# A change to a kernel

A Trainium2 kernel in Tile. Each change is traced through the code before it is run; then its result is given, and at the end why.

## The inputs

From the reference program:

~~~python
D_MODEL = 2048
BATCH = 1
SEQ = 256
DEPTH = 2
A_WIDTH = D_MODEL // 2
A_HEADS = 8
A_HEAD_DIM = A_WIDTH // A_HEADS
GMLP_CHUNK = 128
B_WIDTH = D_MODEL // 2
B_HEAD_DIM = 128
B_HEADS = B_WIDTH // B_HEAD_DIM
HGRN_CHUNK = 64
C_HEAD_DIM = 128
C_HEADS = D_MODEL // C_HEAD_DIM
ATTN_BLOCK = 128
FFN_HIDDEN = ((8 * D_MODEL // 3 + 255) // 256) * 256
CONV_WIDTH = 3
RMS_EPS = 1e-6
N_AB = (DEPTH + 1) // 2
N_C = DEPTH // 2
AB_IN = 2 * A_WIDTH + 4 * B_WIDTH
C_IN = 4 * D_MODEL + C_HEADS
kernel_name = "hybrid_gmlp_hgrn2_fox_convffn"
_drawn_inputs = setup_inputs
def setup_inputs(seed: int = 0) -> dict:
    key = jax.random.key(seed)
    ks = jax.random.split(key, 20)
    f32 = jnp.float32
    def dense(k, shape, fan_in):
        return jax.random.normal(k, shape, f32) * (fan_in ** -0.5)
    def gain(k, shape):
        return 1.0 + 0.02 * jax.random.normal(k, shape, f32)
    def small(k, shape, s=0.02):
        return s * jax.random.normal(k, shape, f32)
    return {
        "x": jax.random.normal(ks[0], (BATCH, SEQ, D_MODEL), f32),
        "mix_norm": gain(ks[1], (DEPTH, D_MODEL)),
        "ab_w_in": dense(ks[2], (N_AB, D_MODEL, AB_IN), D_MODEL),
        "ab_sp_w": dense(ks[3], (N_AB, A_HEADS, GMLP_CHUNK, GMLP_CHUNK), GMLP_CHUNK),
        "ab_sp_b": small(ks[4], (N_AB, A_HEADS, GMLP_CHUNK)),
        "ab_v_norm": gain(ks[5], (N_AB, A_WIDTH)),
        "hgrn_gamma": small(ks[6], (DEPTH + 1, B_WIDTH)),
        "hgrn_o_norm": gain(ks[7], (N_AB, B_HEAD_DIM)),
        "ab_w_out": dense(ks[8], (N_AB, A_WIDTH + B_WIDTH, D_MODEL), A_WIDTH + B_WIDTH),
        "c_w_in": dense(ks[9], (N_C, D_MODEL, C_IN), D_MODEL),
        "c_b_f": small(ks[10], (N_C, C_HEADS), 0.1),
        "c_q_norm": gain(ks[11], (N_C, C_HEAD_DIM)),
        "c_k_norm": gain(ks[12], (N_C, C_HEAD_DIM)),
        "c_w_out": dense(ks[13], (N_C, D_MODEL, D_MODEL), D_MODEL),
        "ffn_norm": gain(ks[14], (DEPTH, D_MODEL)),
        "ffn_w_up": dense(ks[15], (DEPTH, D_MODEL, 2 * FFN_HIDDEN), D_MODEL),
        "ffn_conv_w": dense(ks[16], (DEPTH, CONV_WIDTH, 2 * FFN_HIDDEN), CONV_WIDTH),
        "ffn_conv_b": small(ks[17], (DEPTH, 2 * FFN_HIDDEN)),
        "ffn_w_down": dense(ks[18], (DEPTH, FFN_HIDDEN, D_MODEL), FFN_HIDDEN),
    }
def setup_inputs(seed=0):
    import zlib
    import numpy as np
    out = dict(_drawn_inputs(seed))
    spreads = {}
    factors = {'ab_sp_b': 5.729,
     'ab_v_norm': 7.688,
     'hgrn_gamma': 8.0,
     'hgrn_o_norm': 5.718,
     'c_b_f': 5.06,
     'c_q_norm': 8.0,
     'c_k_norm': 8.0,
     'ffn_norm': 2.862,
     'ffn_conv_b': 3.042}
    for name, (base, spread) in spreads.items():
        noise = np.random.default_rng([zlib.crc32(name.encode()), seed]).standard_normal(out[name].shape)
        drawn = base * np.exp(spread * noise) if base else spread * noise
        out[name] = __import__('jax').numpy.asarray(drawn.astype(out[name].dtype))
    for name, factor in factors.items():
        out[name] = (out[name] * factor).astype(out[name].dtype)
    return out
~~~

## The kernel

This version passes the check below. Parts that the changes do not touch are left out, as marked.

~~~python
import math
from contextlib import ExitStack
import concourse.bass as bass
import concourse.tile as tile
from concourse import mybir
from concourse._compat import with_exitstack
F32 = mybir.dt.float32
F32R = mybir.dt.float32r
BF16 = mybir.dt.bfloat16
AF = mybir.ActivationFunctionType
ALU = mybir.AluOpType
AX = mybir.AxisListType
P = 128
HP = P // 2
S = 256
D = 2048
KT = D // P
NH = 8
CH = 16
HID = 5632
HT = HID // P
STEPS = ((3, 1), (3, 1), (3, 2), (2, 0))
BLK = 32
LAG = 6
LAST = 7
WAIT = 2
JOIN = 12
HALF = 8
EPS = 1e-6
WARM = 8
TWO = 4
HOLD = {6: "hold", 8: "late"}
HALVED = 8
AHEAD = {4: 4, 6: 6}
PAUSE = (0, 1, 3, 5, 8, 11, 14)
BEHIND = {6: 8, 8: 12}
LANE = 64
LEVELS = (64, 32, 16, 8, 4, 2, 1)
NL = len(LEVELS)
MCOLS = 2 * (NL + 1) * P
C_MIX, C_FFN, C_GAM = 0, 32, 64
C_ON, C_VN, C_QN, C_KN, C_BF = 88, 89, 97, 98, 99
C_CW = 100
C_CB = C_CW + 2 * 3 * 2 * HT
NPP = C_CB + 2 * 2 * HT
K_ID, K_TRI, K_CM, K_REV = 0, 128, 256, 384
NK = K_REV + P
LNEXP = "natural_log_exp_and_others"
TABLE = {AF.Ln: LNEXP, AF.Exp: LNEXP, AF.Sigmoid: "sigmoid_and_others",
         AF.Gelu: "gelu_and_others", AF.Silu: "silu_and_others"}
@with_exitstack
def tile_trunk(ctx: ExitStack, tc: tile.TileContext, x, pp_d, cst_d, mlev_d, msk_d,
               w_v, w_f, w_g, w_i, w_q, w_u, w_abo, w_cf, w_cqkv, w_cg, w_co, w_up, w_dn, spw_d, spb_d, out):
    nc = tc.nc
    V, SC, PE = nc.vector, nc.scalar, nc.tensor
    cp = ctx.enter_context(tc.tile_pool(name="cp", bufs=1))
    wp = ctx.enter_context(tc.tile_pool(name="wp", bufs=4))
    apool = ctx.enter_context(tc.tile_pool(name="ap", bufs=KT))
    tp = ctx.enter_context(tc.tile_pool(name="tp", bufs=2))
    pm = ctx.enter_context(tc.tile_pool(name="pm", bufs=4, space=bass.MemoryType.PSUM))
    count = [0]
    def nm(base):
        count[0] += 1
        return f"{base}_{count[0]}"
    xT = []
    xload = []
    for c0, n in ((0, 1), (1, 1), (2, 1), (3, 1), (4, 2), (6, 2), (8, 4), (12, 4)):
        t = cp.tile([P, n, S], F32, tag=f"x{c0}", name=f"x{c0}")
        xload.append((t, c0, n))
        xT += [t[:, i] for i in range(n)]
    fetch = {c0: (t, x[:, c0:c0 + n, :]) for t, c0, n in xload}
    pp = cp.tile([P, -(-NPP // LANE) * LANE], F32, tag="pp", name="pp")
    cst = cp.tile([P, NK], F32, tag="cst", name="cst")
    ones = cp.tile([P, P], F32, tag="ones", name="ones")
    one1 = cp.tile([P, LANE], F32, tag="one1", name="one1")[:, 0:1]
    first_dma = nc.sync.dma_start(*fetch[0])
    SC.dma_start(pp[:, 0:C_FFN], pp_d[:, 0:C_FFN])
    V.memset(ones, 1.0)
    V.memset(one1, 1.0)
    ident = cst[:, K_ID:K_ID + P]
    order = mybir.DependencyInfo(mybir.DependencyClass.NoSync, mybir.DependencyReason.DATA)
    epoch = {"set": None, "load": None, "ops": []}
    def act(out_, in_, func, **kw):
        name = TABLE.get(func)
        if name is not None and name != epoch["set"]:
            ld = SC.preload_act_table_set(name)
            for o in epoch["ops"]:
                tc.add_manual_dep(ld.ins, o.ins.name, order, reason="table order")
            epoch.update(set=name, load=ld, ops=[ld])
        r = SC.activation(out_, in_, func, **kw)
        if name is not None:
            tc.add_manual_dep(r.ins, epoch["load"].ins.name, order, reason="table order")
            epoch["ops"].append(r)
        return r
    def view(ap, off, *dims):
        return bass.AP(ap.tensor, ap.offset + off, [list(ap.ap[0])] + [list(d) for d in dims])
    def turned(ap):
        return view(ap, 0, (1, 2), (2, P))
    def bank(tag="px"):
        n = nm(tag)
        return small["pool"].tile([P, 512], F32, tag=tag, name=n, bufs=small[tag])
    small = {}
    def small_banks(stack, **tags):
        small.update(pool=stack.enter_context(tc.tile_pool(name=nm("px"), bufs=1, space=bass.MemoryType.PSUM)), **tags)
# ... lines 105 to 119 left out
    def start(g):
        if next(g, g) is not g:
            free.append(g)
    def after(n, g):
        soon.append([n, g])
    def behind(r, what):
        if what in deep:
            tc.add_manual_dep(r.ins, deep[what].ins.name, order, reason="behind what was handed over")
        return r
    def act_in(*args, **kw):
        return behind(act(*args, **kw), "act")
    def copy_in(*args, **kw):
        return behind(SC.activation(*args, **kw), "act")
    def sum_in(*args):
        return behind(V.tensor_tensor(*args), "sub")
    def mm_in(*args, **kw):
        return behind(PE.matmul(*args, **kw), "main")
    def turn_in(*args):
        return behind(PE.transpose(*args), "main")
    warm = pm.tile([P, 512], F32, tag="pm", name="warm")
    for i in range(WARM):
        PE.matmul(warm[:, 0:P], ones, ones, start=True, stop=True)
    def drain():
        while flight or queue or free or soon:
            tick()
    deep = {"pool": None, "turn": 0, "dma": first_dma}
    def in_order(r, key="dma"):
        if key in deep:
            tc.add_manual_dep(r.ins, deep[key].ins.name, order, reason="queue order")
        deep[key] = r
        return r
    def weights(src, n, rows=None, single=None):
# ... lines 152 to 156 left out
        w = pool.tile([P, n], F32, tag="w", name=nm("w"), bufs=nw)
        wh = pool.tile([P, n], F32R, tag="wh", name=nm("wh"), bufs=ns)
        wl = pool.tile([P, n], F32R, tag="wl", name=nm("wl"), bufs=ns)
# ... lines 160 to 181 left out
            deep["sub"] = V.tensor_tensor(wl[:, p], w[:, p], wh[:, p].bitcast(F32), ALU.subtract)
        return wh, wl
    def project(wsrc, acts, chunks=(8, 8), k0=0, run=2, narrow=False):
        ps = pm.tile([P, 512], F32, tag="pm", name=nm("pm"))
# ... lines 186 to 207 left out
        return ps
    def project_tok(wsrc, norm, feed=False, ps=None, part=(0, KT)):
        ps = ps or banks_for()
        k, c = part[0], 2
# ... lines 212 to 240 left out
    def project_two(w2, norm):
        both = [banks_for() for _ in w2]
        for k in range(0, TWO, 2):
            ts = []
            for _ in w2:
                deep["turn"] += 1
                ts.append([wp.tile([P, 1024], dt, tag=tag, name=nm(tag), bufs=n)
# ... lines 248 to 264 left out
                    deep["sub"] = V.tensor_tensor(wl[:, c], w[:, c], wh[:, c].bitcast(F32), ALU.subtract)
# ... lines 266 to 272 left out
    def banks_for():
        return [pm.tile([P, 512], F32, tag="pm", name=nm("pm")) for _ in range(2)]
    def project_four(w4, acts, n, k0=0, shift=0, ps=None, part=None):
        ps = ps or banks_for()
        for k in range(*(part or (0, n)), 2):
# ... lines 278 to 280 left out
            for T in range(2):
                for i in range(2):
                    a = acts[k + i]
                    ah, al = a[:, T * P:(T + 1) * P], a[:, S + T * P:S + (T + 1) * P]
                    h, l = (view(t, i * P, (2 * P, 4), (1, P)) for t in (wh, wl))
                    PE.matmul(ps[T], ah, h, start=k + i == 0, stop=False)
                    PE.matmul(ps[T], ah, l, start=False, stop=False)
                    deep["mm"] = deep["main"] = PE.matmul(ps[T], al, h, start=False, stop=k + i == n - 1)
        return ps
    def project_pair(wa, wb, acts, shift=0):
        pa, pb = banks_for(), banks_for()
        for w4, ps, part in ((wa, pa, (0, JOIN)), (wb, pb, (0, HALF)), (wa, pa, (JOIN, KT)), (wb, pb, (HALF, KT))):
            project_four(w4, acts, KT, shift=shift, ps=ps, part=part)
            if part[1] == KT:
                yield ps
    def output(w, acts, shift=0):
        yield from project_pair(w[0:4], w[4:8], acts, shift)
        for q in (2, 3):
            yield project_four(w[4 * q:4 * q + 4], acts, KT, shift=shift)
    def transposed(src, tmp, dst, queues=None):
        for T in range(2):
            V.transpose(tmp.rearrange("p (b m i t) -> p b m i t", b=4, m=4, t=2)[:, :, :, :, T],
                        src(T).rearrange("p (m b j) -> p b m j", m=4, b=4))
        n = 2 * BLK
        for a in range(4):
            for b in range(4):
                qs = queues or (nc.gpsimd, nc.gpsimd, nc.gpsimd, nc.sync)
                qs[(a + b) % len(qs)].dma_start(dst[BLK * b:BLK * (b + 1), :, a * n:(a + 1) * n],
                                  tmp[BLK * a:BLK * (a + 1), b * 4 * n:(b + 1) * 4 * n]
                                  .rearrange("p (m r) -> p m r", m=4))
    def split(dst, src, gain=None, eng=SC, turn=False):
        if turn:
            h, lo = (dst[:, i * S:(i + 1) * S].rearrange("p (t n) -> p t n", t=2) for i in range(2))
            src = turned(src)
            r = SC.activation(h, src, AF.Copy, scale=1.0 if gain is None else gain)
            if gain is None:
                V.tensor_tensor(lo, src, h.bitcast(F32), ALU.subtract)
            else:
                V.scalar_tensor_tensor(lo, src, gain, h.bitcast(F32), ALU.mult, ALU.subtract)
            return r
        elif gain is None:
            SC.activation(dst[:, 0:S], src, AF.Copy)
            V.tensor_tensor(dst[:, S:2 * S], src, dst[:, 0:S].bitcast(F32), ALU.subtract)
        else:
            if eng is SC:
                r = SC.activation(dst[:, 0:S], src, AF.Copy, scale=gain)
            else:
                r = V.tensor_scalar(dst[:, 0:S], src, gain, None, ALU.mult)
            V.scalar_tensor_tensor(dst[:, S:2 * S], src, gain, dst[:, 0:S].bitcast(F32),
                                   ALU.mult, ALU.subtract)
            return r
    def rsq(dst, src, n):
        tag = "sq" if dst.shape[-1] == S else "rm"
        cols = dst.shape[-1] if dst.shape[-1] == S else LANE // math.prod(dst.shape[1:-1])
        m, t = (tp.tile(list(dst.shape[:-1]) + [max(cols, dst.shape[-1])], F32, tag=tag, name=nm(n_))
                [..., 0:dst.shape[-1]] for n_ in ("rm", "rt"))
        V.tensor_scalar(m, src, 1.0 / n, EPS, ALU.mult, ALU.add)
        act(dst, m, AF.Ln)
        act(dst, dst, AF.Exp, scale=-0.5)
        V.scalar_tensor_tensor(t, dst, -0.5, dst, ALU.mult, ALU.mult)
        V.tensor_tensor(t, t, m, ALU.mult)
        V.scalar_tensor_tensor(dst, t, 1.5, dst, ALU.add, ALU.mult)
    def sumsq(dst, src, sq):
        V.tensor_tensor(sq, src, src, ALU.mult)
        V.tensor_reduce(dst, sq.rearrange("p (h d) -> p h d", d=P), AX.X, ALU.add)
    class Norm:
        def __init__(self, col, turn=False):
            self.col = col
            self.turn = turn
            self.Rt = None
            self.a = [None] * KT
            self.acc = cp.tile([P, S], F32, tag="acc", name=nm("acc"), bufs=2)
            self.n = 0
        def feed_split(self, k, eng=SC):
            a = apool.tile([P, 512], F32R, tag="a", name=nm("a"), bufs=KT)
            r = split(a, xT[k], pp[:, self.col + k:self.col + k + 1], eng, self.turn)
            self.a[k] = a
            return r
        def feed_square(self, k, eng=None):
            if self.n == 0:
                r = SC.activation(self.acc, xT[k], AF.Square)
            else:
                sq = tp.tile([P, S], F32, tag="sq", name=nm("sq"))
                r = SC.activation(sq, xT[k], AF.Square)
            if "mm" not in deep:
                tc.add_manual_dep(r.ins, deep["hold"].ins.name, order, reason="not before")
            if self.n:
                (eng or V).tensor_tensor(self.acc, self.acc, sq, ALU.add)
            self.n += 1
        def feed(self, k):
            behind(self.feed_split(k), "act")
            self.feed_square(k)
        def finish_tok(self):
            p2 = bank()
            for T in range(2):
                lhs = self.acc[:, T * P:(T + 1) * P] if not self.turn else view(self.acc, T, (2, P))
                r = PE.matmul(p2[:, 2 * T:2 * T + 2], lhs, ones[:, 0:2], start=True, stop=True)
                if "mm" in deep:
                    tc.add_manual_dep(r.ins, deep["mm"].ins.name, order, reason="not before")
                yield
            Rt = cp.tile([P, LANE], F32, tag="Rt", name=nm("Rt"), bufs=2)[:, 0:2]
            rsq(Rt, p2[:, 0:4].rearrange("p (t two) -> p t two", two=2)[:, :, 0], D)
            self.Rt = Rt
    def add_four(q, ps, z, tmp, dst, nxt):
        for T in range(2):
            SC.activation(z[:, T], ps[T], AF.Copy)
        transposed(lambda T: z[:, T], tmp, dst)
        def rest():
            for i in range(4):
                m = 4 * q + i
                sum_in(xT[m], xT[m], dst[:, i], ALU.add)
                nxt.feed(m)
                if q < 3 or i % 2:
                    yield
            if q == 3:
                for _ in range(WAIT):
                    yield
                yield from nxt.finish_tok()
        after(LAST if q == 3 else LAG + 2 if q < 2 else LAG, rest())
    def mixer_ab(norm):
        es = ExitStack()
        hp = es.enter_context(tc.tile_pool(name="hp", bufs=1))
        small_banks(es, px=2, levels=2)
        level = [bank("levels") for _ in range(2)]
        dp = es.enter_context(tc.tile_pool(name="da", bufs=1, space=bass.MemoryType.DRAM))
        def big(n, dtype=F32):
            return hp.tile([P, 1024], dtype, tag="big", name=nm(n), bufs=NH)
        room = []
        def quad(n):
            if not room:
                t = big(n, F32R)
                room.extend((t[:, 0:512], t[:, 512:1024]))
            return room.pop(0)
        def keep(n):
            return hp.tile([P, S], F32, tag="keep", name=nm(n), bufs=2 * NH)
        gv = []
        def finish():
            for k in range(KT):
                norm.feed_square(k)
                if k in PAUSE:
                    yield
            yield from norm.finish_tok()
            for T in range(2):
                act(gv[0][:, T], gv[0][:, T], AF.Gelu, scale=norm.Rt[:, T:T + 1])
        both = project_two(w_v, norm)
        for g in range(2):
            if g == 0:
                project_tok(w_v[0], norm, feed=True, ps=both[0], part=(TWO, HALVED))
                queue.append(finish())
            ps = project_tok(w_v[g], norm, feed=g == 0, ps=both[g], part=(TWO if g else HALVED, KT))
            v = hp.tile([P, 2, 512], F32, tag="tok", name=nm("gv"), bufs=2)
            gv.append(v)
# ... lines 433 to 435 left out
            else:
                drain()
                Rt = norm.Rt
                for T in range(2):
                    act(v[:, T], ps[T], AF.Gelu, scale=Rt[:, T:T + 1])
        A = norm.a
        def fetch_late(*args):
            r = SC.dma_start(*args)
            tc.add_manual_dep(r.ins, deep["late"].ins.name, order, reason="queue order")
        fetch_late(cst, cst_d)
        fetch_late(pp[:, C_FFN:C_CW], pp_d[:, C_FFN:C_CW])
        wt = [hp.tile([P, 1024], F32, tag="QK", name=nm("wt"), bufs=2).rearrange("p (h c) -> p h c", h=NH)
              for _ in range(2)]
        fetch_late(wt[0], spw_d)
        fetch_late(wt[1], spb_d.partition_broadcast(P))
        fetch_late(pp[:, C_CW:NPP], pp_d[:, C_CW:NPP])
        msk = hp.tile([P, NL - 1, HP], BF16, tag="msk", name="msk")
        tri = hp.tile([P, 2, HP], F32, tag="tri", name="tri")
        eye = hp.tile([P, HP], F32, tag="eye", name="eye")
        sts = [hp.tile([P, 2, P], F32, tag=f"st{i}", name=f"st{i}") for i in range(4)]
        kst = hp.tile([P, NL * P], F32, tag="E", name="kst", bufs=2)
        fetch_late(kst, msk_d)
        ss = hp.tile([P, LANE], F32, tag="ss", name="ss")
        def values():
            full = kst.rearrange("p (l c) -> p l c", l=NL)
            for g in range(2):
                k = slice(g * HP, (g + 1) * HP)
                behind(V.tensor_copy(msk[k], full[k, 1:, k]), "sub")
            sum_in(eye, ident[:, 0:HP], ident[:, HP:P], ALU.add)
            yield
            behind(V.memset(tri, 0.0), "sub")
            for li in range(1, NL):
                n = LEVELS[li]
                part = view(tri[:, 1], 0, (2 * n, 32 // n), (n - HP, 2), (1, n))
                V.tensor_tensor(part, part, msk[:, li - 1].rearrange("p (b two n) -> p b two n", two=2, n=n), ALU.add)
            yield
            for st in sts:
                behind(V.memset(st, 0.0), "sub")
            yield
            sum_in(wt[0], wt[0], cst[:, K_TRI:K_TRI + P].unsqueeze(1).to_broadcast([P, NH, P]), ALU.mult)
            yield
            for g in range(2):
                for T in range(2):
                    i = (2 * g + T) * 4
                    j = hp.tile([P, 512], F32, tag="smk", name=nm("junk"), bufs=1)
                    sum_in(j, gv[g][:, T], gv[g][:, T], ALU.mult)
                    V.tensor_reduce(ss[:, i:i + 4], j.rearrange("p (h d) -> p h d", d=P), AX.X, ALU.add)
                    yield
            rsq(ss[:, 0:2 * NH], ss[:, 0:2 * NH], P)
            for g in range(2):
                for T in range(2):
# ... lines 487 to 491 left out
        def mix(h):
            ps = bank()
            for c in range(2):
                d0 = (h % 4) * P
                mm_in(ps[:, c * P:(c + 1) * P], gv[h // 4][:, c, d0:d0 + P], wt[0][:, h],
                          start=True, stop=True)
            V.scalar_tensor_tensor(mg[h].rearrange("p (c t) -> p c t", c=2),
                                   ps[:, 0:S].rearrange("p (c t) -> p c t", c=2),
                                   pp[:, C_VN + h:C_VN + h + 1],
                                   wt[1][:, h].unsqueeze(1).to_broadcast([P, 2, P]),
                                   ALU.mult, ALU.add)
        def mixes():
            yield from values()
            for h in range(NH):
                mix(h)
                yield
        after(4, mixes())
        gam = pp[:, C_GAM:C_GAM + 3 * NH]
        gm = hp.tile([P, LANE], F32, tag="gm", name="gm")
# ... lines 511 to 525 left out
        od = dp.tile([NH, P], F32, tag="od", name="od")
        orow = hp.tile([P, NH * P], F32, tag="orow", name="orow")
        ot = hp.tile([P, LANE], F32, tag="ot", name="ot")
# ... lines 529 to 532 left out
        dgc = hp.tile([P, LANE], F32, tag="dgc", name="dgc")[:, 0:2 * NH].rearrange("p (h t) -> p h t", t=2)
        def turn(w4, late=False, use=None):
            ps = project_four(w4, A, KT)
            z = big("z").rearrange("p (t c) -> p t c", t=2)
            for T in range(2):
                SC.activation(z[:, T], ps[T], AF.Copy, scale=Rt[:, T:T + 1])
            if use is not None:
                use(z)
            t = hp.tile([P, 1024], F32, tag="QK", name=nm("turn"), bufs=2) if late else big("turn")
            t = t.rearrange("p (m t) -> p m t", m=4)
            transposed(lambda T: z[:, T], hp.tile([P, 1024], F32, tag="tmp", name=nm("tmp"), bufs=1), t)
            return t
        def natural(z):
            return view(z, 0, (1, 2), (2, P))
        lf, kq, pair = [], [], []
        def gates(h, z):
            l = keep("lf")
            if h % 2 == 0:
                pair[:] = [big("kq").rearrange("p (h s n) -> p h s n", h=2, s=4)]
            t = pair[0][:, h % 2]
            act_in(l.rearrange("p (t n) -> p t n", t=2), natural(z), AF.Sigmoid)
            act_in(t[:, 0:2], natural(z), AF.Sigmoid, scale=-1.0)
            V.tensor_scalar(t[:, 0:2], t[:, 0:2], omlb[:, h:h + 1], None, ALU.mult)
            lf.append(l)
            kq.append(t)
        def four_gates(j, z):
            for i in range(4):
                gates(4 * j + i, z[:, i])
                yield
# ... lines 562 to 564 left out
        def hgrn(h):
# ... lines 566 to 569 left out
            dg = hp.tile([P, 2, HP], F32, tag="dg", name=nm("dg"), bufs=4)
# ... lines 571 to 574 left out
            E = hp.tile([P, NL, 2, P], F32, tag="E", name=nm("E"), bufs=2)
            tot, off = l, 0
            tots = hp.tile([P, S + P], F32, tag="tot", name=nm("tot"), bufs=1)
# ... lines 578 to 614 left out
            s128 = hp.tile([P, 2, P], F32, tag="s128", name=nm("s128"), bufs=2)
# ... lines 616 to 619 left out
            smk = hp.tile([P, NL - 1, HP], F32, tag="smk", name=nm("smk"), bufs=1)
            V.tensor_tensor(smk, level[i][:, HP:NL * HP].rearrange("p (l c) -> p l c", l=NL - 1), msk, ALU.mult)
            own = hp.tile([P, HP], F32, tag="own", name=nm("own"))
# ... lines 623 to 642 left out
            so = hp.tile([P, LANE], F32, tag="so", name=nm("so"), bufs=2)[:, 0:2]
# ... lines 644 to 650 left out
        def queries(j, z):
            while len(kq) < 4 * j + 4:
                yield
            for i in range(4):
                t = kq[4 * j + i]
                copy_in(view(t, 3 * P, (-P, 2), (1, P)), natural(z[:, i]), AF.Copy)
                after((4, 3)[j] * i + 1 - i // 2, hgrn(4 * j + i))
                if i % 2:
                    yield
        keys = [None]
        def of_keys(j):
            def use(z):
                k = keys[0] = hp.tile([P, 2, 512], F32, tag="kt", name=nm("kt"))
                act(k, z, AF.Sigmoid, scale=-1.0)
                V.tensor_tensor(k, k, orow[:, 512 * j:512 * (j + 1)].unsqueeze(1)
                                .to_broadcast([P, 2, 512]), ALU.mult)
            return use
        def of_queries(j):
            def use(z):
                k = keys[0]
                for i in range(4):
                    for T in range(2):
                        kk = k[:, T, i * P:(i + 1) * P]
                        V.scalar_tensor_tensor(kk, kk, 1.0, z[:, T, i * P:(i + 1) * P], ALU.mult, ALU.mult,
                                               accum_out=dgc[:, 4 * j + i, T:T + 1])
            return use
        for j in range(2):
# ... lines 678 to 680 left out
            itok = hp.tile([P, 2, 512], F32, tag="tok", name=nm("itok"), bufs=2)
# ... lines 682 to 684 left out
        def gated(j, ps):
            z = big("zg")
            for T in range(2):
                c = slice(T * 512, (T + 1) * 512)
                act(z[:, c], ps[T], AF.Silu, scale=Rt[:, T:T + 1])
                V.tensor_tensor(z[:, c], z[:, c], itoks[j][:, T], ALU.mult)
            yield
            t = hp.tile([P, 1024], F32, tag="QK", name=nm("turn"), bufs=2).rearrange("p (m t) -> p m t", m=4)
            transposed(lambda T: z[:, T * 512:(T + 1) * 512],
                       hp.tile([P, 1024], F32, tag="tmp", name=nm("tmp"), bufs=1), t)
            for _ in range(LAG):
                yield
            gain = pp[:, C_ON:C_ON + 1]
            for i in range(4):
                y = yB[8 + 4 * j + i] = quad("yb")
                hi, lo = (y[:, c * S:(c + 1) * S].rearrange("p (t u n) -> p t u n", t=2, u=2) for c in range(2))
                copy_in(hi, view(t[:, i], 0, (2, 2), (1, 2), (4, P // 2)), AF.Copy, scale=gain)
                for u in range(2):
                    V.scalar_tensor_tensor(lo[:, :, u], view(t[:, i], u, (2, 2), (4, P // 2)), gain,
                                           hi[:, :, u].bitcast(F32), ALU.mult, ALU.subtract)
                if i % 2:
                    yield
        def spatial(j, z):
# ... lines 708 to 712 left out
            for i in range(4):
# ... lines 714 to 716 left out
                yB[b] = quad("ya")
                split(yB[b], mg[b], turn=True)
                yield
                yield
        for j in range(2):
            after(LAG, spatial(j, turn(w_u[4 * j:4 * j + 4], late=True)))
        for j in range(2):
            start(gated(j, project_four(w_g[4 * j:4 * j + 4], A, KT)))
        nxt = Norm(C_FFN, turn=True)
        for q, ps in enumerate(output(w_abo, yB, NH)):
            z = hp.tile([P, 2, 512], F32, tag="tok", name=nm("zo"), bufs=2)
            tmp = hp.tile([P, 1024], F32, tag="E", name=nm("tmp"), bufs=2)
            dst = hp.tile([P, 1024], F32, tag="QK", name=nm("turn"), bufs=2)
            dst = dst.rearrange("p (m t) -> p m t", m=4)
            add_four(q, ps, z, tmp, dst, nxt)
        es.close()
        return nxt
    def mixer_c(norm):
        es = ExitStack()
        hp = es.enter_context(tc.tile_pool(name="cpool", bufs=1))
        raw = es.enter_context(tc.tile_pool(name="raw", bufs=1))
        dp = es.enter_context(tc.tile_pool(name="dp", bufs=1, space=bass.MemoryType.DRAM))
        A = norm.a
        pa, pb, n = [bank() for _ in range(2)], banks_for(), CH + 512
        def keys_gate(part):
            for k in range(*part):
                if k % 2 == 0:
                    tick()
                if k % 2 == 0:
                    kg = raw.tile([P, 2, n], F32, tag="kg", name=nm("w"), bufs=3)
                w = kg[:, k % 2]
                wh = wp.tile([P, n], F32R, tag="wh", name=nm("wh"), bufs=3)
                wl = wp.tile([P, n], F32R, tag="wl", name=nm("wl"), bufs=3)
                nc.gpsimd.dma_start(w[:, 0:CH], w_cf[:, k * P:k * P + CH])
                nc.sync.dma_start(w[:, CH:n], w_cqkv[CH // 4][:, k * 512:(k + 1) * 512])
                deep["act"] = SC.activation(wh, w, AF.Copy)
                deep["sub"] = V.tensor_tensor(wl, w, wh.bitcast(F32), ALU.subtract)
                a = norm.a[k]
                for T in range(2):
                    ah, al = a[:, T * P:(T + 1) * P], a[:, S + T * P:S + (T + 1) * P]
                    for j, (a_, t) in enumerate(((ah, wh), (ah, wl), (al, wh))):
                        begin, end = k + j == 0, k == KT - 1 and j == 2
                        PE.matmul(pa[T][:, 0:CH + S], a_, t[:, 0:CH + S], start=begin, stop=end)
                        deep["main"] = PE.matmul(pb[T][:, 0:S], a_, t[:, CH + S:n], start=begin, stop=end)
        first = banks_for()
        for part, other in (((0, JOIN), (0, HALF)), ((JOIN, KT), (HALF, KT))):
            project_tok(w_cqkv[0], norm, ps=first, part=part)
            keys_gate(other)
        drain()
        depth[0] = 1
        Rt = norm.Rt
        yB = []
        gq = hp.tile([P, LANE], F32, tag="gq", name="gq")[:, 0:1]
        V.tensor_scalar(gq, pp[:, C_QN:C_QN + 1], float(P) ** -0.5, None, ALU.mult)
        ct = hp.tile([P, 2, 2 * CH], F32, tag="ct", name="ct")[..., 0:CH]
        cb = hp.tile([P, CH * S], F32, tag="big", name="cb").rearrange("p (h s) -> p h s", s=S)
        def rows(to, of):
            behind(V.memset(to[:, 0, 0:1], 0.0), "sub")
            nc.gpsimd.dma_start(to, of)
            yield
        def forget():
            fs = [hp.tile([P, 6 * P], F32, tag="tP", name=nm("f"), bufs=2) for _ in range(2)]
            f, fa, fc, on = (fs[i // 2][0:CH, i % 2 * S:(i % 2 + 1) * S] for i in range(4))
            ft = hp.tile([P, 2, LANE], F32, tag="ft", name="ft")
            V.memset(on, 1.0)
            for T in range(2):
                SC.activation(ft[:, T, 0:CH], pa[T][:, 0:CH], AF.Copy, scale=Rt[:, T:T + 1])
            yield
            yield
            ps = bank()
            for T in range(2):
                turn_in(ps[0:CH, T * P:(T + 1) * P], ft[:, T, 0:CH], ident)
            behind(V.tensor_scalar(f, ps[0:CH, 0:S], pp[0:CH, C_BF:C_BF + 1], None, ALU.add), "sub")
            yield
            copy_in(fa, f, AF.Abs)
            act(fa, fa, AF.Exp, scale=-1.0)
            act(fa, fa, AF.Ln, bias=one1[0:CH])
            yield
            V.scalar_tensor_tensor(f, f, 0.0, fa, ALU.min, ALU.subtract)
            V.tensor_tensor_scan(fc, on, f, 0.0, ALU.mult, ALU.add)
            cd = dp.tile([CH, S], F32, tag="cd", name="cd")
            nc.gpsimd.dma_start(cd, fc)
            for g in range(4):
                c = slice(4 * g, 4 * g + 4)
                after(5 + 8 * g, rows(cb[:, c], cd[c].partition_broadcast(P)))
            yield
            ps = bank()
            for T in range(2):
                turn_in(ps[:, T * CH:(T + 1) * CH], fc[:, T * P:(T + 1) * P], ident[0:CH, 0:CH])
            V.tensor_copy(ct, ps[:, 0:2 * CH].rearrange("p (t c) -> p t c", t=2))
        left = [CH]
        os_ = []
        done = [0] * (CH // 4)
        def attend(h0, q, k, v, o):
            pair = range(h0, h0 + 2)
            while ready[0] < 2 * (h0 // 4 + 1):
                yield
            qks = []
            for h in pair:
                qk = hp.tile([P, 2, S], F32, tag="qk", name=nm("qk"), bufs=2)
                for j, (t, g) in enumerate(((q, gq), (k, pp[:, C_KN:C_KN + 1]))):
                    copy_in(qk[:, j].rearrange("p (t n) -> p t n", t=2), turned(t[:, h % 4]), AF.Copy, scale=g)
                qks.append(qk)
            yield
            scs = []
            for h, qk in zip(pair, qks):
                sp = bank()
                mm_in(sp[:, 0:P], qk[:, 0, 0:P], qk[:, 1, 0:P], start=True, stop=True)
                mm_in(sp[:, P:3 * P], qk[:, 0, P:S], qk[:, 1], start=True, stop=True)
                sc = hp.tile([P, 3, P], F32, tag="sc", name=nm("sc"), bufs=3)
                scf = sc.rearrange("p a b -> p (a b)")
                V.scalar_tensor_tensor(scf[:, 0:P], sp[:, 0:P], ct[:, 0, h:h + 1], cb[:, h, 0:P],
                                       ALU.add, ALU.subtract)
                V.scalar_tensor_tensor(scf[:, P:3 * P], sp[:, P:3 * P], ct[:, 1, h:h + 1], cb[:, h],
                                       ALU.add, ALU.subtract)
                V.tensor_tensor(sc[:, 0::2], sc[:, 0::2], cst[:, K_CM:K_CM + P].unsqueeze(1)
                                .to_broadcast([P, 2, P]), ALU.add)
                mxs = hp.tile([P, LANE], F32, tag="mxs", name=nm("mxs"), bufs=2)[:, 0:2]
                sms = hp.tile([P, LANE], F32, tag="sms", name=nm("sms"), bufs=4)[:, 0:2]
                parts = ((0, P), (P, 3 * P))
                for T, (a, b) in enumerate(parts):
                    V.tensor_reduce(mxs[:, T:T + 1], scf[:, a:b], AX.X, ALU.max, negate=True)
                for T, (a, b) in enumerate(parts):
                    act(scf[:, a:b], scf[:, a:b], AF.Exp, bias=mxs[:, T:T + 1], accum_out=sms[:, T:T + 1])
# ... lines 841 to 847 left out
            yield
            n = 6 * BLK
            tP = hp.tile([P, 6 * P], F32, tag="tP", name=nm("tP"), bufs=2)
            pt = raw.tile([P, 2, CH + 512], F32, tag="kg", name=nm("pt"), bufs=3)
# ... lines 852 to 855 left out
            for a in range(4):
                for b in range(4):
                    qs = (nc.gpsimd, nc.gpsimd, nc.gpsimd, nc.sync)
                    qs[(a + b) % 4].dma_start(pt[BLK * b:BLK * (b + 1), a * n:(a + 1) * n],
                                              tP[BLK * a:BLK * (a + 1), b * n:(b + 1) * n])
            def values():
                for i, h in enumerate(pair):
                    op = bank()
                    v0, v1 = (v[:, T, h % 4 * P:(h % 4 + 1) * P] for T in range(2))
                    mm_in(op[:, 0:S], v0, view(pt, 3 * i * BLK, (BLK, 2), (n, 4), (1, BLK)),
                          start=True, stop=False, skip_group_check=True)
                    PE.matmul(op[:, P:S], v1, view(pt, (3 * i + 2) * BLK, (n, 4), (1, BLK)),
                              start=False, stop=True, skip_group_check=True)
                    SC.activation(o[:, h % 4], op[:, 0:S], AF.Copy)
                    done[h // 4] += 1
                    yield
            after(LAG, values())
        def piece(tag, bufs):
            return hp.tile([P, 1024], F32, tag=tag, name=nm(tag), bufs=bufs).rearrange("p (t c) -> p t c", t=2)
        def flat(t):
            return t.rearrange("p t c -> p (t c)")
        def heads(t):
            return flat(t).rearrange("p (m t) -> p m t", m=4)
        ready = [0]
        def turn(z, t):
            ss = hp.tile([P, 2, LANE // 2], F32, tag="ss", name=nm("ss"), bufs=2)[..., 0:4]
            for T in range(2):
                s = hp.tile([P, 512], F32, tag="junk", name=nm("junk"), bufs=1)
                sumsq(ss[:, T], z[:, T], s)
                yield
            rsq(ss, ss, P)
            for T in range(2):
                z4 = z[:, T].rearrange("p (h d) -> p h d", d=P)
# ... lines 889 to 893 left out
            ready[0] += 1
        for g in range(CH // 4):
            qkv = []
            for j in range(3):
# ... lines 898 to 919 left out
        def gate(q, z, open_):
# ... lines 921 to 936 left out
            def times(i):
                both = turned(heads(t)[:, i])
                sum_in(both, both, os_[q][:, i].rearrange("p (t n) -> p t n", t=2), ALU.mult)
            def high(i):
                if not room:
                    tag, n = ("big", 8) if not yB else ("o", 2)
                    w = hp.tile([P, n * 512], F32R, tag=tag, name=nm("yc"), bufs=1 if n > 2 else CH // 4)
                    room.extend(w[:, c * 512:(c + 1) * 512] for c in range(n))
                y = room.pop(0)
                src = view(heads(t)[:, i], 0, (2, 2), (1, 2), (4, P // 2))
                h, lo = (y[:, i_ * S:(i_ + 1) * S].rearrange("p (t u n) -> p t u n", t=2, u=2) for i_ in range(2))
                copy_in(h, src, AF.Copy)
                ys.append((y, lo, src, h))
            def low(i):
                y, lo, src, h = ys[i]
                sum_in(lo, src, h.bitcast(F32), ALU.subtract)
                yB.append(y)
# ... lines 954 to 963 left out
        gone = [0]
        for q in range(CH // 4):
            ps = project_four(w_cg[4 * q:4 * q + 4], A, KT)
            z = piece("z", 2)
            for T in range(2):
                if left[0]:
                    SC.activation(z[:, T], ps[T], AF.Copy, scale=Rt[:, T:T + 1])
                else:
                    act(z[:, T], ps[T], AF.Sigmoid, scale=Rt[:, T:T + 1])
            start(gate(q, z, not left[0]))
        nxt = Norm(C_FFN + KT, turn=True)
        for q, ps in enumerate(output(w_co, yB)):
            add_four(q, ps, piece("z", 2), flat(piece("tmp", 2)), heads(piece("turn", 4)), nxt)
        es.close()
        return nxt
    def ffn(l, norm, last):
        es = ExitStack()
        hp = es.enter_context(tc.tile_pool(name="fp", bufs=1))
        deep.update(pool=es.enter_context(tc.tile_pool(name="fw", bufs=1)), turn=0)
        A = norm.a
        depth[0] = 4
        nxt = None if last else Norm(C_MIX + KT)
        def room():
            return (hp.tile([P, 1024], F32, tag="tmp", name=nm("tmp"), bufs=1),
                    hp.tile([P, 4, S], F32, tag="zt", name=nm("zt"), bufs=2))
        def four(j0, ps=None, lag=LAG):
            ps = ps or project_four(w_up[l, j0:j0 + 4], A, KT)
            tmp, zt = room()
            def empty():
                while norm.Rt is None:
                    yield
                z = [hp.tile([P, 512], F32, tag="z", name=nm("z"), bufs=2) for _ in range(2)]
                for T in range(2):
                    SC.activation(z[T], ps[T], AF.Copy, scale=norm.Rt[:, T:T + 1])
                transposed(lambda T: z[T], tmp, zt, (nc.sync, nc.gpsimd))
                for _ in range(lag):
                    yield
            return zt, empty()
        def conv(z, j, half):
            def w(i):
                c = C_CW + (l * 3 + i) * 2 * HT + j
                return pp[:, c:c + 1]
            cb = C_CB + l * 2 * HT + j
            c = hp.tile([P, S], F32, tag="conv", name=nm("conv"), bufs=6)
            copy_in(c, z, AF.Identity, bias=pp[:, cb:cb + 1], scale=w(2))
            V.scalar_tensor_tensor(c[:, 1:], z[:, :S - 1], w(1), c[:, 1:], ALU.mult, ALU.add)
            V.scalar_tensor_tensor(c[:, 2:], z[:, :S - 2], w(0), c[:, 2:], ALU.mult, ALU.add)
            return c
        def up(j0, lag):
# ... lines 1013 to 1015 left out
            def gate():
                yield from ea
                for i in range(4):
                    a = conv(za[:, i], j0 + i, 0)
                    act(a, a, AF.Silu)
                    ca.append(a)
                    yield
            start(gate())
            zb, eb = four(HT + j0, pair and next(pair), lag)
            def fill():
                yield from eb
                for i in range(4):
                    b = conv(zb[:, i], HT + j0 + i, 1)
                    V.tensor_tensor(b, b, ca[i], ALU.mult)
                    t = hp.tile([P, 512], F32R, tag="hid", name=nm("hid"), bufs=20)
                    split(t, b, turn=True)
                    hid.append(t)
                    yield
            start(fill())
        y = hp.tile([P, 2, D], F32, tag="y", name=nm("y"))
        def add_y(q, finish):
            tmp, zt = room()
            end = last and finish and q == 2
            transposed(lambda T: y[:, T, q * 512:(q + 1) * 512], tmp, zt,
                       (nc.sync, SC, nc.gpsimd) if end else (nc.sync, nc.gpsimd))
            def rest():
                for i in range(4):
                    m = 4 * q + i
                    r = sum_in(xT[m], xT[m], zt[:, i], ALU.add)
                    if end:
                        deep["early"] = r
                        tc.add_manual_dep(r.ins, deep["sum"].ins.name, order, reason="after an earlier sum")
                    if finish:
                        finish_x(m)
                    if (q < 3 or i % 2) and not end:
                        yield
                if q == 3 and not last:
                    for _ in range(WAIT):
                        yield
                    yield from nxt.finish_tok()
            after(2 if end else LAST if q == 3 else LAG, rest())
        def finish_x(m):
            if not last:
                nxt.feed(m)
            elif m == 7:
                SC.dma_start(out[:, 6:8, :], xload[5][0])
            elif m in (9, 11):
                SC.dma_start(out[:, m - 1:m + 1, :], xload[6][0][:, m - 9:m - 7])
            elif m < 4:
                nc.sync.dma_start(out[:, m, :], xT[m])
            elif m == 5:
                nc.sync.dma_start(out[:, 4:6, :], xload[4][0])
            elif m == 13:
                nc.sync.dma_start(out[:, 12:14, :], xload[7][0][:, 0:2])
            elif m == 14:
                nc.sync.dma_start(out[:, 14, :], xT[14])
            elif m == 15:
                SC.dma_start(out[:, 15, :], xT[15])
        def down(k0, hid, first, final):
            n = len(hid)
            for q in range(4):
                if last and final and q == 3:
                    for m in range(4 * q, KT):
# ... lines 1079 to 1081 left out
                        if not end:
                            t = tp.tile([P, S], F32, tag="ev", name=nm("ev"), bufs=3)
                            SC.activation(t.rearrange("p (n t) -> p n t", t=2),
                                          view(ps, S, (1, P), (P, 2)), AF.Copy)
                            V.tensor_tensor(xT[m], xT[m], t, ALU.add)
                        r = V.tensor_tensor(x2, x2, view(ps, 0, (1, P), (P, 2)), ALU.add)
                        if end:
                            tc.add_manual_dep(r.ins, deep["early"].ins.name, order, reason="last")
# ... lines 1090 to 1093 left out
                for T in range(2):
# ... lines 1095 to 1097 left out
                    else:
                        V.tensor_tensor(d, d, ps[T], ALU.add)
                if final:
                    add_y(q, True)
# ... lines 1102 to 1116 left out
        es.close()
        return nxt
    norm = mixer_ab(Norm(C_MIX))
    small_banks(ctx, px=4)
    norm = ffn(0, norm, False)
    norm = mixer_c(norm)
# ... lines 1123 to 1143 left out
def kernel(**inputs):
# ... lines 1145 to 1149 left out
    def cols(v):
        return np.ascontiguousarray(v.reshape(-1, P).T)
    def blocks(w, n=P):
        k, m = w.shape
        return np.ascontiguousarray(
            w.reshape(k // P, P, m // n, n).transpose(2, 1, 0, 3)).reshape(m // n, P, k // P * n)
    bf = np.zeros((P, 1), np.float32)
    bf[:CH, 0] = a["c_b_f"][0]
    pp = np.concatenate([
        cols(a["mix_norm"]), cols(a["ffn_norm"]), cols(a["hgrn_gamma"]), cols(a["hgrn_o_norm"]),
        cols(a["ab_v_norm"]), cols(a["c_q_norm"]), cols(a["c_k_norm"]), bf,
        cols(a["ffn_conv_w"]), cols(a["ffn_conv_b"])], axis=1)
    assert pp.shape == (P, NPP)
    cst, mlev, msk = _constants(np)
    def ab(part):
        c = "uvqfig".index(part) * (D // 2)
        return a["ab_w_in"][0][:, c:c + D // 2]
# ... lines 1167 to 1184 left out
    for name, v in arrays.items():
        v = np.ascontiguousarray(v)
        feed[f"in_{name}"] = v
        args.append(nc.dram_tensor(f"in_{name}", v.shape, F32, kind="ExternalInput").ap())
    args.append(nc.dram_tensor("out", (P, KT, S), F32, kind="ExternalOutput").ap())
# ... lines 1190 to 1194 left out
~~~

## The check

Each version is built for the chip and then run in the instruction-level simulator with its race detector on. The run must end, and the outputs must be finite and agree with the reference within bounds. A version can fail by a data race, a semaphore race, a deadlock, NaN or inf, wrong values, a read of memory that it has not written, or a refusal by the build. The simulator fills memory that was never written with NaN and refuses most reads of bytes that still belong to an earlier tile. Tile gives a tile its slot at its first write; tiles of one tag take their slots in the order in which the code first writes them, while other ready work may be reordered; a deadlock over slots is found when the kernel is built. The race detector takes semaphore waits and drains, with what follows from them, as order. Queue order serves between TensorE's matmuls and transposes, except in the row-tile case below; on another engine it does not order a compute instruction's write after an earlier compute instruction's read, whatever the distance. It also counts as data races, when nothing orders them, two engines on one PSUM bank and 32-partition quadrant, reads included; two matmuls from different row tiles of one tiling mode into one bank and quadrant; and two Pool instructions in which different Q7 cores both read or both write the same 16 partitions, the cores being counted from each operand's start partition. A wait on an engine's compute instruction covers its earlier compute instructions. Most reads of SBUF or PSUM bytes last written under another tensor's name are refused, padding included.

## Change 1, to the kernel above

~~~diff
--- before.py
+++ after.py
@@ -57,6 +57,7 @@
     wp = ctx.enter_context(tc.tile_pool(name="wp", bufs=4))
     apool = ctx.enter_context(tc.tile_pool(name="ap", bufs=KT))
     tp = ctx.enter_context(tc.tile_pool(name="tp", bufs=2))
+    drams = ctx.enter_context(tc.tile_pool(name="drams", bufs=1, space=bass.MemoryType.DRAM))
     pm = ctx.enter_context(tc.tile_pool(name="pm", bufs=4, space=bass.MemoryType.PSUM))
     count = [0]
     def nm(base):
@@ -370,6 +371,28 @@
         def feed(self, k):
             behind(self.feed_split(k), "act")
             self.feed_square(k)
+        def finish_moved(self):
+            at = tp.tile([P, S], F32, tag="sq", name=nm("at"))
+            if self.turn:
+                src = view(self.acc, 0, (1, 2), (2 * BLK, 4), (2, BLK))
+            else:
+                src = self.acc.rearrange("p (t b j) -> p t b j", t=2, b=4)
+            V.transpose(at.rearrange("p (t b i) -> p t b i", t=2, b=4), src)
+            part = cp.tile([P, LANE], F32, tag="part", name=nm("part"))
+            behind(V.tensor_reduce(part[:, 0:8].rearrange("p (b t) -> p t b", t=2),
+                                   at.rearrange("p (t b i) -> p t b i", t=2, b=4), AX.X, ALU.add), "sub")
+            far = drams.tile([P, 8], F32, tag="far", name=nm("far"))
+            nc.gpsimd.dma_start(far, part[:, 0:8])
+            near = part[:, 8:16].rearrange("p (a t) -> p a t", t=2)
+            for b in range(4):
+                nc.gpsimd.dma_start(near[BLK * b:BLK * (b + 1)],
+                                    far[:, 2 * b:2 * b + 2].rearrange("(a j) t -> j a t", a=4))
+            for _ in range(WAIT + 2):
+                yield
+            Rt = cp.tile([P, LANE], F32, tag="Rt", name=nm("Rt"), bufs=2)[:, 0:4]
+            behind(V.tensor_reduce(Rt[:, 2:4], near.rearrange("p a t -> p t a"), AX.X, ALU.add), "sub")
+            rsq(Rt[:, 0:2], Rt[:, 2:4], D)
+            self.Rt = Rt[:, 0:2]
         def finish_tok(self):
             p2 = bank()
             for T in range(2):
@@ -393,9 +416,7 @@
                 if q < 3 or i % 2:
                     yield
             if q == 3:
-                for _ in range(WAIT):
-                    yield
-                yield from nxt.finish_tok()
+                yield from nxt.finish_moved()
         after(LAST if q == 3 else LAG + 2 if q < 2 else LAG, rest())
     def mixer_ab(norm):
         es = ExitStack()
@@ -777,16 +798,20 @@
         def forget():
             fs = [hp.tile([P, 6 * P], F32, tag="tP", name=nm("f"), bufs=2) for _ in range(2)]
             f, fa, fc, on = (fs[i // 2][0:CH, i % 2 * S:(i % 2 + 1) * S] for i in range(4))
-            ft = hp.tile([P, 2, LANE], F32, tag="ft", name="ft")
+            ft = hp.tile([P, 4, BLK], F32, tag="ft", name="ft")
             V.memset(on, 1.0)
+            V.memset(ft, 0.0)
+            V.memset(fs[1][0:BLK, 0:S], 0.0)
             for T in range(2):
                 SC.activation(ft[:, T, 0:CH], pa[T][:, 0:CH], AF.Copy, scale=Rt[:, T:T + 1])
             yield
-            yield
-            ps = bank()
-            for T in range(2):
-                turn_in(ps[0:CH, T * P:(T + 1) * P], ft[:, T, 0:CH], ident)
-            behind(V.tensor_scalar(f, ps[0:CH, 0:S], pp[0:CH, C_BF:C_BF + 1], None, ALU.add), "sub")
+            behind(V.transpose(ft[:, 2:4], ft[:, 0:2]), "sub")
+            for a in range(4):
+                nc.gpsimd.dma_start(f.rearrange("c (t a i) -> c t a i", t=2, a=4)[:, :, a],
+                                    ft[BLK * a:BLK * a + CH, 2:4])
+            for _ in range(4):
+                yield
+            behind(V.tensor_scalar(f, f, pp[0:CH, C_BF:C_BF + 1], None, ALU.add), "sub")
             yield
             copy_in(fa, f, AF.Abs)
             act(fa, fa, AF.Exp, scale=-1.0)
@@ -800,10 +825,11 @@
                 c = slice(4 * g, 4 * g + 4)
                 after(5 + 8 * g, rows(cb[:, c], cd[c].partition_broadcast(P)))
             yield
-            ps = bank()
-            for T in range(2):
-                turn_in(ps[:, T * CH:(T + 1) * CH], fc[:, T * P:(T + 1) * P], ident[0:CH, 0:CH])
-            V.tensor_copy(ct, ps[:, 0:2 * CH].rearrange("p (t c) -> p t c", t=2))
+            rest = [t[0:BLK, 2 * S:3 * S] for t in fs]
+            V.transpose(rest[0], fs[1][0:BLK, 0:S])
+            for a in range(4):
+                nc.gpsimd.dma_start(ct[BLK * a:BLK * (a + 1)],
+                                    rest[0].rearrange("i (t a c) -> i t a c", t=2, a=4)[:, :, a, 0:CH])
         left = [CH]
         os_ = []
         done = [0] * (CH // 4)
@@ -1050,9 +1076,7 @@
                     if (q < 3 or i % 2) and not end:
                         yield
                 if q == 3 and not last:
-                    for _ in range(WAIT):
-                        yield
-                    yield from nxt.finish_tok()
+                    yield from nxt.finish_moved()
             after(2 if end else LAST if q == 3 else LAG, rest())
         def finish_x(m):
             if not last:
~~~

### Trace

1. The hunks.
- Adds DRAM pool `drams`.
- Adds `finish_moved`: tile `at` (tag "sq", `tp`, 2 slots), `part` (`cp`, one slot, [128, 64]), `far` (DRAM, [128, 8]), `Rt` widened to 4 columns; one `V.transpose`, two reduces, five GpSimd DMAs.
- `add_four` calls `finish_moved` instead of the `WAIT` yields and `finish_tok`; bank `p2` and two matmuls go.
- `forget`: `ft` becomes [128, 4, 32]; two memsets; two PE transposes become one `V.transpose` and four DMAs into `f`.
- `forget` end: two PE transposes and the copy become `V.transpose` into `rest[0]` and four DMAs into `ct`.
- `add_y` calls `finish_moved`.

2. Does `finish_moved` sum the right tokens? The Trainium skill ("VectorE: DVE Perf Modes") states that the DVE transpose works on independent 32×32 blocks. Without `turn`, column t·128+b·32+j of `acc` is token j of block (t, b). After the transpose, `at[32a+j, t, b, i] = acc[32a+i, t, b, j]`. The reduce over i gives `part[32a+j, 2b+t]`, the partial sum of feature quadrant a. The DMA for b writes `near[32b+j, a, t] = far[32a+j, 2b+t]`. For b=0 it reads columns 0:2 into partitions 0–31; for b=3 columns 6:8 into partitions 96–127. The last reduce adds over a, so `Rt[p, 2+t]` is the full sum for token t·128+p. This equals `finish_tok`, whose `lhs` is `acc[:, T*P:(T+1)*P]`.

3. The turned case. `finish_tok` used `view(self.acc, T, (2, P))`: column T+2n. The new view has steps (1,2), (64,4), (2,32): column t+64b+2j = t+2(32b+j), so n = 32b+j. Largest column: 1+192+62 = 255, inside 256. The mapping agrees.

4. Are the operands legal? Both sides of the transpose are SBUF fp32, [128, 2, 4, 32], three free dims, innermost 32, with an inner source step of 2 in the turned case. The reduce output `"p (b t) -> p t b"` has shape [128, 2, 4], which matches the input [128, 2, 4, 32] reduced on X. In the DMAs the split `(a j)` of rows sits on `far`, the DRAM side; the SBUF side `near[32b:32b+32]` takes partitions from dim 0 only. The Trainium skill ("DMA: Bandwidth & Descriptors") warns against an SBUF-side pattern that steps partitions in a later dim and places such blocking on the DRAM side, which is where it is. Each such DMA moves 32×4 runs of 8 bytes, 128 descriptors, contiguous in the last dim.

5. Who writes what is read? `part[:, 0:8]` is written by the reduce before the DMA to `far`. `far` is written whole and then read. `part[:, 8:16]` is covered by the four DMAs: partitions 0–127, columns 8+2a+t. `Rt[:, 2:4]` is written before `rsq` reads it, and `rsq` writes `Rt[:, 0:2]` with the same shape [128, 2] as before, so tag "rm" is used as in the passing code. All accesses go through tiles, whose dependencies Tile turns into semaphore waits, DMA after DMA included.

6. Slots. `at` takes tag "sq", written after the sixteenth `feed_square`. The previous holders are `sq` tiles, released by `tensor_tensor(self.acc, self.acc, sq, ...)`, which need nothing from `at`. `at` is released by the first reduce. `part` has one slot; there are three calls (after `mixer_ab`, after `ffn(0)`, after `mixer_c`), and each earlier `part` and `far` tile is released by its own last reduce, long before. `Rt` tiles number four with `bufs=2`, as before: the third waits for the readers of the first, all in `mixer_ab`. No cycle forms here.

7. Trace timing of `norm.Rt`. Before, `Rt` was set after 2 + 2 yields. Now it is set after `WAIT + 2` = 4 yields: the same count. Readers guard themselves with `while norm.Rt is None: yield` or follow `drain()`. The transpose that reads `acc` comes after `nxt.feed(15)`, so `acc` is complete in program order. The `behind(..., "sub")` edges point to instructions already traced, so they run forward only. The removed matmuls carried only ordering edges to `deep["mm"]`; their data waits leave with them.

8. First transpose in `forget`. `ft[:, 0:2]` is zeroed, then columns 0:16 of each block get the gates. After `V.transpose(ft[:, 2:4], ft[:, 0:2])`, `ft[32a+c, 2+T, i] = ft[32a+i, T, c]`. Source bytes 0–255 and destination bytes 256–511 of the row do not overlap. The DMA for a reads partitions 32a..32a+15 and writes `f[c, T·128+32a+i]`: a=0 fills columns 0–31 and 128–159, a=3 fills 96–127 and 224–255. All 256 columns on 16 partitions are written, and the token is T·128+32a+i, as the PE transpose gave. The padding columns 16:32 are read as zeros under the name `ft`, thanks to `V.memset(ft, 0.0)`. The bias add then runs in place on `f`.

9. Layout of `fs`. `f` = `fs[0][0:16, 0:256]`, `fa` = `fs[0][0:16, 256:512]`, `fc` = `fs[1][0:16, 0:256]`, `on` = `fs[1][0:16, 256:512]`. Each tile has 768 columns, so `rest[0]` = `fs[0][0:32, 512:768]` is free room. The memset of `fs[1][0:32, 0:256]` leaves `on` alone; the scan later overwrites rows 0–15, and rows 16–31 stay zero for the transpose.

10. Second transpose. Shape [32, 256] is eight blocks: `rest[0][i, 32m+c] = fc[c, 32m+i]`, with m = 4t+a. The DMA for a writes `ct[32a+i, t, c]` for c < 16, the cumulative gate of token 128t+32a+i. The old copy gave `ct[p, T, c] = fc[c, T·128+p]`; these are equal. Shapes are [32, 2, 16] on both sides; all 128 partitions of `ct[..., 0:16]` are covered, and `attend` reads only `ct[:, 0 or 1, h]`.

11. Is `ct` still written in trace order before `attend` reads it? Yields before the `ct` write were 2+1+1+1 = 5; now 1+4+1+1+1 = 8. The `cb` rows also move three ticks later. `attend` waits on `ready[0] >= 2`, which needs both `turn` generators for q and k, after a further projection of sixteen k-tiles with ticks. Where `forget` is started, and `tick`, are left out, so the margin cannot be counted. `cb` group 0 lands 7+6 ticks after the start, and group 3 a further 24; three groups of projections separate their readers. An early read would meet unwritten memory.

12. Tag "tP" has two slots, both held by `fs`. First writes are now `fs[1]` (memsets) and then `fs[0]` (DMA), the same order as before, where `on` came first. `fs[0]` lives until the `ct` DMAs finish; these precede the scores that `attend`'s own `tP` needs, so the release cannot wait on its successor. Banks `pa` are read at the same point as before, and two "px" allocations fewer only ease the pool.

13. Space. `part` adds 256 bytes per partition; `ft` stays at 512 bytes. The total cannot be formed from the printed lines.

14. Weighing. Both index mappings and the norm sums reproduce the old values, every newly read byte has a writer under its own name, and no slot cycle appears. Open points are the three-tick delay of `ct` and `cb` in unseen scheduling code and the 256 extra bytes. The riskiest new access is the transpose reading rows 16–31 of `fs[1]`, closed by `V.memset(fs[1][0:BLK, 0:S], 0.0)`. The forecast is that this version passes.

Verdict before the run: it passes the check (chance of passing: 77 in 100).

### Result

The version passed the check. It also gave the right result on a Trainium2 chip.

## Why change 1 passed

A near version read memory that it had not written, or went out of bounds:

~~~text
RuntimeError: Attempt to read data for sbuf tensor f_1880_10506 (id: 1768) accessed memory that's potentially conflicting with
  - hid_1580_8842 (line 1055, id: 1488)
~~~

From that version to this one:

~~~diff
--- before.py
+++ after.py
@@ -802,4 +802,5 @@
             V.memset(on, 1.0)
             V.memset(ft, 0.0)
+            V.memset(fs[1][0:BLK, 0:S], 0.0)
             for T in range(2):
                 SC.activation(ft[:, T, 0:CH], pa[T][:, 0:CH], AF.Copy, scale=Rt[:, T:T + 1])
~~~

The riskiest new read is `V.transpose(rest[0], fs[1][0:BLK, 0:S])` at the end of `forget`. The Trainium skill ("VectorE: DVE Perf Modes") states that the DVE transpose works on 32×32 blocks, so the source spans partitions 0–31, although `fc` holds only `CH` = 16 rows. The scan writes rows 0–15, columns 0–255, of `fs[1]`. Rows 16–31 have one writer under that name: `V.memset(fs[1][0:BLK, 0:S], 0.0)`.

The near version lacks this line. Its message names a read of `f_1880_10506` over bytes still held by `hid_1580_8842`. The `fs` tiles are named by `nm("f")`, and `hid` is a tile of the pool that `ffn` closes before `mixer_c` opens its own. The message names no instruction, but the added line writes only rows 0–31, columns 0–255, of `fs[1]`, and the only printed read there beyond the scan's rows 0–15 is this transpose. The deciding rule is the check's: most reads of bytes last written under another tensor's name are refused, padding included. The original kernel was safe because its PE transposes at that point read `fc`, only `CH` partitions.

Rows 16–31 become columns 16–31 of each block of `rest[0]`, and the DMAs into `ct` take `[:, :, a, 0:CH]`. By the code the stale values would be dropped, so the near version would likely give right values on a chip (not run). `V.memset(ft, 0.0)` does the same job for the first transpose.

The trace in hindsight. One detail of step 6 is false but harmless: `far` is last read by the four DMAs into `part`, so they release it, not a reduce. Step 9 decided it, and step 14 named the memset of `fs[1][0:BLK, 0:S]` as the closing line, the one the near version lacks. The counts hold: column 255, 128 descriptors, yields 5 against 8, 256 bytes for `part`. Steps 6, 7 and 12 leaned partly on left-out lines: the readers of `Rt` and the rest of `attend`. Step 11 left the three-tick delay of `ct` and `cb` open, and step 13 left space open. The pass settles both, and the legality of the strided transpose source from step 4, which the chip run also confirms.

To carry over. When a PE transpose of fewer than 32 rows or columns is replaced by the DVE's 32×32 block transpose, check that the padding of each source block is written under the source tile's own name before the read, even where the padding is discarded afterwards.
